# AdaLN modulation moved from broadcast rows to per-partition columns, applied after the transpose of the normalised input, with the first blocks transposed early

A Trainium2 kernel in Tile, reviewed for correctness before it was run.

## The reference

~~~python
import jax, jax.numpy as jnp
from jax import lax
import numpy as np
D_MODEL = 1024
BATCH = 1
SEQ = 1024
DEPTH = 2
RET_HEADS = 4
RET_DK = 64
RET_DV = 128
RET_CHUNK = 128
RET_THETA = 10000.0
DSA_HEADS = 8
DSA_KV_HEADS = 2
DSA_DH = 64
DSA_ROT = DSA_DH // 4
ROPE_THETA = 500000.0
IDX_HEADS = 4
IDX_DH = 64
IDX_ROT = IDX_DH // 4
TOPK_MAX = 256
Q_BLOCK = 128
GLA_HEADS = 4
GLA_DK = 64
GLA_DV = 128
GLA_RANK = 16
GLA_TAU = 16.0
GLA_CHUNK = 64
N_BRANCH = 3
RMS_EPS = 1e-6
RET_W = RET_HEADS * RET_DV
DSA_W = DSA_HEADS * DSA_DH
GLA_W = GLA_HEADS * GLA_DV
IN_SPLITS = (
    ("ret_q", RET_HEADS * RET_DK), ("ret_k", RET_HEADS * RET_DK),
    ("ret_v", RET_W), ("ret_g", RET_W),
    ("dsa_q", DSA_W), ("dsa_k", DSA_KV_HEADS * DSA_DH), ("dsa_v", DSA_KV_HEADS * DSA_DH),
    ("dsa_g", DSA_W),
    ("idx_q", IDX_HEADS * IDX_DH), ("idx_k", IDX_DH), ("idx_w", IDX_HEADS),
    ("gla_q", GLA_HEADS * GLA_DK), ("gla_k", GLA_HEADS * GLA_DK),
    ("gla_v", GLA_W), ("gla_g", GLA_W), ("gla_a", GLA_RANK),
    ("merge", N_BRANCH * D_MODEL),
)
IN_WIDTH = sum(w for _, w in IN_SPLITS)
kernel_name = "hybrid_retention_dsa_gla_gated_merge"
def rms_norm(x, gain=None):
    xf = x.astype(jnp.float32)
    y = xf * lax.rsqrt(jnp.mean(xf * xf, axis=-1, keepdims=True) + RMS_EPS)
    if gain is not None:
        y = y * gain.astype(jnp.float32)
    return y.astype(x.dtype)
def split_proj(p):
    bounds = np.cumsum([w for _, w in IN_SPLITS])[:-1].tolist()
    parts = jnp.split(p, bounds, axis=-1)
    return {name: t for (name, _), t in zip(IN_SPLITS, parts)}
def rope(x, pos, rot_dim, theta):
    half = rot_dim // 2
    freqs = theta ** (-jnp.arange(half, dtype=jnp.float32) * 2.0 / rot_dim)
    ang = pos.astype(jnp.float32)[..., None] * freqs
    cos = jnp.cos(ang)[:, :, None, :]
    sin = jnp.sin(ang)[:, :, None, :]
    xf = x.astype(jnp.float32)
    x1 = xf[..., :half]
    x2 = xf[..., half:rot_dim]
    out = jnp.concatenate([x1 * cos - x2 * sin, x2 * cos + x1 * sin, xf[..., rot_dim:]], axis=-1)
    return out.astype(x.dtype)
def retention(q, k, v, pos):
    dt = v.dtype
    B, S, H, dk = q.shape
    dv = v.shape[-1]
    C = RET_CHUNK
    n = S // C
    q = rope(q, pos, dk, RET_THETA).astype(jnp.float32) * (dk ** -0.5)
    k = rope(k, pos, dk, RET_THETA).astype(jnp.float32)
    v = v.astype(jnp.float32)
    log_g = jnp.log1p(-jnp.exp2(-5.0 - jnp.arange(H, dtype=jnp.float32)))
    idx = jnp.arange(C, dtype=jnp.float32)
    rel = idx[:, None] - idx[None, :]
    decay = jnp.where(rel >= 0, jnp.exp(log_g[:, None, None] * jnp.maximum(rel, 0.0)), 0.0)
    qc = q.reshape(B, n, C, H, dk)
    kc = k.reshape(B, n, C, H, dk)
    vc = v.reshape(B, n, C, H, dv)
    scores = jnp.einsum('bnihd,bnjhd->bnhij', qc, kc) * decay
    o_intra = jnp.einsum('bnhij,bnjhe->bnihe', scores, vc)
    to_end = jnp.exp((C - 1 - idx)[:, None] * log_g[None, :])
    kv = jnp.einsum('bnjhd,bnjhe->bnhde', kc * to_end[None, None, :, :, None], vc)
    chunk_decay = jnp.exp(C * log_g)[None, :, None, None]
    def step(state, kv_n):
        return chunk_decay * state + kv_n, state
    _, prev = lax.scan(step, jnp.zeros((B, H, dk, dv), jnp.float32), jnp.moveaxis(kv, 1, 0))
    prev = jnp.moveaxis(prev, 0, 1)
    q_dec = qc * jnp.exp((idx + 1.0)[:, None] * log_g[None, :])[None, None, :, :, None]
    o_cross = jnp.einsum('bnihd,bnhde->bnihe', q_dec, prev)
    return (o_intra + o_cross).reshape(B, S, H, dv).astype(dt)
def gla(q, k, v, log_a):
    dt = v.dtype
    B, S, H, dk = q.shape
    dv = v.shape[-1]
    C = GLA_CHUNK
    n = S // C
    q = q.astype(jnp.float32) * (dk ** -0.5)
    k = k.astype(jnp.float32)
    v = v.astype(jnp.float32)
    log_a = log_a.astype(jnp.float32)
    causal = jnp.tril(jnp.ones((C, C), bool))
    def to_chunks(t):
        return jnp.moveaxis(t.reshape(B, n, C, H, t.shape[-1]), 1, 0)
    def step(state, inp):
        qn, kn, vn, an = inp
        bcum = jnp.cumsum(an, axis=1)
        diff = bcum[:, :, None] - bcum[:, None, :]
        w = jnp.exp(jnp.where(causal[None, :, :, None, None], diff, -jnp.inf))
        attn = jnp.einsum('bihd,bjhd,bijhd->bhij', qn, kn, w)
        o = (jnp.einsum('bhij,bjhe->bihe', attn, vn)
             + jnp.einsum('bihd,bhde->bihe', qn * jnp.exp(bcum), state))
        b_last = bcum[:, -1]
        new = (jnp.exp(b_last)[..., None] * state
               + jnp.einsum('bjhd,bjhe->bhde', kn * jnp.exp(b_last[:, None] - bcum), vn))
        return new, o
    _, o = lax.scan(step, jnp.zeros((B, H, dk, dv), jnp.float32),
                    (to_chunks(q), to_chunks(k), to_chunks(v), to_chunks(log_a)))
    return jnp.moveaxis(o, 0, 1).reshape(B, S, H, dv).astype(dt)
def dsa_attention(q, k, v, q_idx, k_idx, w_idx, pos):
    B, S, H, dh = q.shape
    KV = k.shape[2]
    G = H // KV
    topk = min(TOPK_MAX, S // 4)
    QB = Q_BLOCK
    nb = S // QB
    q = rope(q, pos, DSA_ROT, ROPE_THETA)
    k = rope(k, pos, DSA_ROT, ROPE_THETA)
    q_idx = rope(q_idx, pos, IDX_ROT, ROPE_THETA)
    k_idx_f = rope(k_idx[:, :, None], pos, IDX_ROT, ROPE_THETA)[:, :, 0].astype(jnp.float32)
    w_f = w_idx.astype(jnp.float32) * (IDX_HEADS ** -0.5)
    key_pos = jnp.arange(S)
    def blockify(t):
        return jnp.moveaxis(t.reshape(B, nb, QB, *t.shape[2:]), 1, 0)
    def one_block(inp):
        qb, qib, wb, tb = inp
        s = jnp.einsum('bqhd,bsd->bqhs', qib.astype(jnp.float32), k_idx_f) * (IDX_DH ** -0.5)
        score = jnp.einsum('bqh,bqhs->bqs', wb, jax.nn.relu(s))
        visible = key_pos[None, :] <= tb[:, None]
        score = jnp.where(visible[None], score, -jnp.inf)
        _, sel = lax.top_k(score, topk)
        valid = sel <= tb[None, :, None]
        ks = jax.vmap(lambda kk, ii: kk[ii])(k, sel)
        vs = jax.vmap(lambda vv, ii: vv[ii])(v, sel)
        qg = qb.reshape(B, QB, KV, G, dh)
        logits = jnp.einsum('bqngd,bqknd->bqngk', qg, ks).astype(jnp.float32) * (dh ** -0.5)
        logits = jnp.where(valid[:, :, None, None, :], logits, -jnp.inf)
        p = jax.nn.softmax(logits, axis=-1).astype(vs.dtype)
        o = jnp.einsum('bqngk,bqknd->bqngd', p, vs)
        return o.reshape(B, QB, H * dh)
    t_blocks = jnp.arange(S).reshape(nb, QB)
    out = lax.map(one_block, (blockify(q), blockify(q_idx), blockify(w_f), t_blocks))
    return jnp.moveaxis(out, 0, 1).reshape(B, S, H * dh)
def setup_inputs(seed: int = 0) -> dict:
    key = jax.random.key(seed)
    ks = jax.random.split(key, 16)
    D = D_MODEL
    nrm = jax.random.normal
    x = nrm(ks[0], (BATCH, SEQ, D), jnp.float32)
    c = nrm(ks[1], (BATCH, D), jnp.float32)
    positions = (jnp.arange(SEQ, dtype=jnp.int32)[None, :]
                 + jax.random.randint(ks[2], (BATCH, 1), 0, 4096, dtype=jnp.int32))
    ada_w = nrm(ks[3], (DEPTH, D, 3 * D), jnp.float32) * (0.1 * D ** -0.5)
    ada_b = nrm(ks[4], (DEPTH, 3 * D), jnp.float32) * 0.02
    pre_norm = 1.0 + 0.05 * nrm(ks[5], (DEPTH, D), jnp.float32)
    post_norm = 1.0 + 0.05 * nrm(ks[6], (DEPTH, D), jnp.float32)
    w_in = nrm(ks[7], (DEPTH, D, IN_WIDTH), jnp.float32) * (D ** -0.5)
    gla_w_lr = nrm(ks[8], (DEPTH, GLA_RANK, GLA_HEADS * GLA_DK), jnp.float32) * (GLA_RANK ** -0.5)
    gla_b_lr = 0.1 * nrm(ks[9], (DEPTH, GLA_HEADS * GLA_DK), jnp.float32)
    w_br_ret = nrm(ks[10], (DEPTH, RET_W, D), jnp.float32) * (RET_W ** -0.5)
    w_br_dsa = nrm(ks[11], (DEPTH, DSA_W, D), jnp.float32) * (DSA_W ** -0.5)
    w_br_gla = nrm(ks[12], (DEPTH, GLA_W, D), jnp.float32) * (GLA_W ** -0.5)
    w_out = nrm(ks[13], (DEPTH, D, D), jnp.float32) * (D ** -0.5)
    return {"x": x, "c": c, "positions": positions, "ada_w": ada_w, "ada_b": ada_b,
            "pre_norm": pre_norm, "post_norm": post_norm, "w_in": w_in,
            "gla_w_lr": gla_w_lr, "gla_b_lr": gla_b_lr, "w_br_ret": w_br_ret,
            "w_br_dsa": w_br_dsa, "w_br_gla": w_br_gla, "w_out": w_out}
def reference(x, c, positions, ada_w, ada_b, pre_norm, post_norm, w_in, gla_w_lr, gla_b_lr,
              w_br_ret, w_br_dsa, w_br_gla, w_out):
    B, S, D = x.shape
    c_act = jax.nn.silu(c)
    for l in range(DEPTH):
        mod = c_act @ ada_w[l] + ada_b[l]
        shift, scale, gate = jnp.split(mod, 3, axis=-1)
        h = rms_norm(x, pre_norm[l]) * (1.0 + scale[:, None]) + shift[:, None]
        p = split_proj(h @ w_in[l])
        ret = retention(p["ret_q"].reshape(B, S, RET_HEADS, RET_DK),
                        p["ret_k"].reshape(B, S, RET_HEADS, RET_DK),
                        p["ret_v"].reshape(B, S, RET_HEADS, RET_DV), positions)
        ret = rms_norm(ret).reshape(B, S, RET_W) * jax.nn.silu(p["ret_g"])
        dsa = dsa_attention(p["dsa_q"].reshape(B, S, DSA_HEADS, DSA_DH),
                            p["dsa_k"].reshape(B, S, DSA_KV_HEADS, DSA_DH),
                            p["dsa_v"].reshape(B, S, DSA_KV_HEADS, DSA_DH),
                            p["idx_q"].reshape(B, S, IDX_HEADS, IDX_DH),
                            p["idx_k"], p["idx_w"], positions)
        dsa = dsa * jax.nn.silu(p["dsa_g"])
        log_a = jax.nn.log_sigmoid((p["gla_a"] @ gla_w_lr[l] + gla_b_lr[l]).astype(jnp.float32)) / GLA_TAU
        gl = gla(p["gla_q"].reshape(B, S, GLA_HEADS, GLA_DK),
                 p["gla_k"].reshape(B, S, GLA_HEADS, GLA_DK),
                 p["gla_v"].reshape(B, S, GLA_HEADS, GLA_DV),
                 log_a.reshape(B, S, GLA_HEADS, GLA_DK))
        gl = rms_norm(gl).reshape(B, S, GLA_W) * jax.nn.silu(p["gla_g"])
        g = jax.nn.sigmoid(p["merge"]).reshape(B, S, N_BRANCH, D)
        y = (g[:, :, 0] * (ret @ w_br_ret[l])
             + g[:, :, 1] * (dsa @ w_br_dsa[l])
             + g[:, :, 2] * (gl @ w_br_gla[l]))
        y = y @ w_out[l]
        x = x + gate[:, None] * rms_norm(y, post_norm[l])
    return x
_drawn_inputs = setup_inputs
def setup_inputs(seed=0):
    import zlib
    import numpy as np
    out = dict(_drawn_inputs(seed))
    spreads = {}
    factors = {'pre_norm': 5.45,
     'post_norm': 8.0,
     'gla_w_lr': 7.748,
     'gla_b_lr': 49.143,
     'w_br_dsa': 5.296}
    for name, (base, spread) in spreads.items():
        noise = np.random.default_rng([zlib.crc32(name.encode()), seed]).standard_normal(out[name].shape)
        drawn = base * np.exp(spread * noise) if base else spread * noise
        out[name] = __import__('jax').numpy.asarray(drawn.astype(out[name].dtype))
    for name, factor in factors.items():
        out[name] = (out[name] * factor).astype(out[name].dtype)
    return out
~~~

## The kernel before

This version passed the check below.

Parts that the change does not touch are left out, as marked.

~~~python
import math
from contextlib import ExitStack
from functools import partial
from itertools import zip_longest
import concourse.bass as bass
import concourse.tile as tile
from concourse import mybir
from concourse._compat import with_exitstack
FT = mybir.dt.float32
FR = mybir.dt.float32r
BF = mybir.dt.bfloat16
U8 = mybir.dt.uint8
I32 = mybir.dt.int32
AF = mybir.ActivationFunctionType
OP = mybir.AluOpType
S = 1024
TOPK = 256
D = 1024
NB = 8
DEPTH = 2
INW = 7764
EPS = 1e-6
C_RQ, C_RK, C_RV, C_RG = 0, 256, 512, 1024
C_DQ, C_DK, C_DG = 1536, 2048, 2304
C_IQ, C_GQ, C_GK, C_GV, C_GG, C_GA, C_MG = 2816, 3140, 3396, 3652, 4164, 4676, 4692
RELEASE = (None, None, 0, 2, 4, 6, 8, 10, 12, 14, 16, 19, 22, 25, 28, 31)
AHEAD = 2
PB = 4
LEVELS = (32, 16, 8, 4, 2, 1)
INVIS = -1e38
TAKEN = -3e38
NEG = -1e30
TWO_PI = 2.0 * math.pi
# ... lines 34 to 36 left out
MAGIC = 12582912.0
PI_LO = 3.1415925
K_FR, K_ID, K_HS, K_DEC, K_QD, K_TE, K_CD, K_SEL, K_CAU, K_END = 0, 40, 168, 170, 682, 938, 942, 944, 1008, 1136
def make_consts():
# ... lines 41 to 54 left out
    c[:, K_SEL:K_SEL + 64] = 0.5 * (np.arange(128)[:, None] % 64 == np.arange(64)[None, :])
    c[:, K_ID:K_ID + 128] = i == j
    c[:64, K_HS], c[64:, K_HS + 1] = 1, 1
    m = np.zeros((128, 512), np.float32)
    jj = np.arange(128)
    for n, h in enumerate(LEVELS):
        sec = np.array([p for p in range(128) if (p // h) % 2])
        m[:, n * 64:(n + 1) * 64] = (jj[:, None] // (2 * h) == sec[None, :] // (2 * h)) & ((jj[:, None] // h) % 2 == 0)
# ... lines 63 to 65 left out
def tile_trunk(ctx: ExitStack, tc: tile.TileContext, x, c, positions, ada_w, ada_b, pre_norm, post_norm,
# ... lines 67 to 69 left out
    V, A, G, T, SY = nc.vector, nc.scalar, nc.gpsimd, nc.tensor, nc.sync
    PS = bass.MemoryType.PSUM
    def tap(name, ap):
        if dbg and name in dbg:
            SY.dma_start(dbg[name], ap)
    consts = ctx.enter_context(tc.tile_pool(name="consts", bufs=1))
    hpool = ctx.enter_context(tc.tile_pool(name="hpool", bufs=1))
    ring = ctx.enter_context(tc.tile_pool(name="ring", bufs=4))
    small = ctx.enter_context(tc.tile_pool(name="small", bufs=1))
    dram = ctx.enter_context(tc.tile_pool(name="dram", bufs=1, space=bass.MemoryType.DRAM))
    psum = ctx.enter_context(tc.tile_pool(name="psum", bufs=1, space=PS))
    def pool(name, bufs=1, side=None):
        return tc.alloc_tile_pool(name=name, bufs=bufs, side=side, reuse_waits="tile")
    turn = {"acc": 0, "tp": 0, "o": 0, "sc": 0}
    own = {"acc": 1, "tp": 2, "o": 1, "sc": 2}
    spare = {"x": "acc", "y": "acc"}
    def bank(tag):
        extra = [e for e in sorted(spare) if spare[e] == tag]
        n = turn[tag] = (turn[tag] + 1) % (own[tag] + len(extra))
        if n < len(extra):
            return psum.tile([128, 512], FT, tag=extra[n], bufs=1, name=tag)
        return psum.tile([128, 512], FT, tag=tag, bufs=own[tag], name=tag)
    def acc():
        return bank("acc")
    def tpp():
        return bank("tp")
    def otp():
        return bank("o")
    def scp():
        return bank("sc")
    kc = consts.tile([128, K_CAU], FT, name="kc")
    km = consts.tile([128, 512], U8, name="km")
    ident = kc[:, K_ID:K_ID + 128]
    negh = consts.tile([128, 32], FT, name="negh")
    V.memset(negh, -0.5)
    halfpi = consts.tile([128, 1], FT, name="halfpi")
    V.memset(halfpi, math.pi / 2)
    cau_bf = consts.tile([128, 256], BF, name="cau_bf")
    cau_inv = consts.tile([128, 128], FT, name="cau_inv")
    sn = consts.tile([128, NB, 40], FT, name="sn")
    nsn = consts.tile([128, NB, 40], FT, name="nsn")
    cs = consts.tile([128, NB, 40], FT, name="cs")
    hTh = hpool.tile([128, 8, S], FR, name="hTh")
    hTl = hpool.tile([128, 8, S], FR, name="hTl")
    yscr = dram.tile([2, 8, 128, S], FT, name="yscr")
    xscr = dram.tile([NB, 128, D], FT, name="xscr")
    mscr = dram.tile([8, 128, S], FT, name="mscr")
    gscr = dram.tile([NB, 128, 512], FT, name="gscr")
    rows = dram.tile([DEPTH, 3, D], FT, name="rows")
    def rsq(dst, ssq, n, mul, eps):
        G.tensor_scalar(dst, ssq, mul, eps, op0=OP.mult, op1=OP.add)
        G.tensor_tensor(out=dst, in0=dst, in1=negh[:, :n], op=OP.pow)
    ones = consts.tile([128, 128], FT, name="ones")
    V.memset(ones, 1.0)
    runs = consts.tile([128, 256], BF, name="runs")
    V.memset(runs, 1.0)
    V.memset(runs.rearrange("p (c t) -> p c t", t=64)[:, :, 0:1], 0.0)
    th = consts.tile([128, 8], FT, name="th")
    p0 = pool("p0")
    pxt = pool("pxt")
    px = pool("px")
    paw = pool("paw")
    SY.dma_start(kc[:, :K_DEC], kconst[:, :K_DEC])
    ct = p0.tile([128, 8], FT, name="ct")
    SY.dma_start(ct, c.rearrange("o (k p) -> p (o k)", p=128), allow_slow_non_contiguous=True)
    A.activation(th, ct, AF.Tanh, scale=0.5)
    V.scalar_tensor_tensor(th, th, 1.0, ct, op0=OP.add, op1=OP.mult)
    V.tensor_scalar(th, th, 0.5, None, op0=OP.mult)
    def wload(src, segs, nk=8):
        got = []
        for q in range(nk // 2):
            raw = ring.tile([128, 2, 256], FT, tag="raw", bufs=3, name="raw")
            off = 0
            for c0, n in segs:
                SY.dma_start(raw[:, :, off:off + n],
                             src[q * 256:(q + 1) * 256, c0:c0 + n].rearrange("(k p) n -> p k n", p=128))
                off += n
            hi = ring.tile([128, 2, 256], FR, tag="whi", bufs=10, name="whi")
            lo = ring.tile([128, 2, 256], FR, tag="wlo", bufs=10, name="wlo")
            A.copy(hi[:, :, :off], raw[:, :, :off])
            G.tensor_sub(lo[:, :, :off], raw[:, :, :off], hi[:, :, :off].bitcast(FT))
            got += [(hi[:, j], lo[:, j]) for j in range(2)]
        return got
    def wtiles(pl, width, tag, nk=8):
        return [(pl.tile([128, 2, width], FR, name=f"{tag}h{q}"), pl.tile([128, 2, width], FR, name=f"{tag}l{q}"))
                for q in range(nk // 2)]
    def wfill(got, src, parts):
        for q, (hi, lo) in enumerate(got):
            at = 0
            for segs in parts:
                raw = ring.tile([128, 2, 256], FT, tag="raw", bufs=3, name="raw")
                off = 0
                for c0, n in segs:
                    SY.dma_start(raw[:, :, off:off + n],
                                 src[q * 256:(q + 1) * 256, c0:c0 + n].rearrange("(k p) n -> p k n", p=128))
                    off += n
                o_ = slice(at, at + off)
                A.copy(hi[:, :, o_], raw[:, :, :off])
                G.tensor_sub(lo[:, :, o_], raw[:, :, :off], hi[:, :, o_].bitcast(FT))
                at += off
        return got
    def wkeep(pl, src, parts, tag, nk=8):
        return by_k(wfill(wtiles(pl, sum(n for segs in parts for _, n in segs), tag, nk), src, parts))
    def by_k(tiles):
        return [(hi[:, j], lo[:, j]) for hi, lo in tiles for j in range(2)]
    def wide(src, c0, kept):
        got = []
        for k in range(8):
            raw = ring.tile([128, 512], FT, tag="raw", bufs=3, name="raw")
            SY.dma_start(raw, src[k * 128:(k + 1) * 128, c0:c0 + 512])
            if k < 8 - len(kept):
                hi = ring.tile([128, 512], FR, tag="whi", bufs=10, name="whi")
                lo = ring.tile([128, 512], FR, tag="wlo", bufs=10, name="wlo")
            else:
                hi, lo = kept[k - 8]
            A.copy(hi, raw)
            G.tensor_sub(lo, raw, hi.bitcast(FT))
            got.append((hi, lo))
        return got
    def mm3(ps, ah, al, bh, bl, start, stop):
        T.matmul(ps, ah, bh, start=start, stop=False)
        T.matmul(ps, ah, bl, start=False, stop=False)
        T.matmul(ps, al, bh, start=False, stop=stop)
    def nat(w, p, n):
        ps = acc()
        for k in range(8):
            hi, lo = w[k]
            mm3(ps[:, :n], hTh[:, k, p * 128:(p + 1) * 128], hTl[:, k, p * 128:(p + 1) * 128],
                hi[:, :n], lo[:, :n], k == 0, k == 7)
        return ps
    def trans(w, cb, hf):
        ps = acc()
        cs_ = slice(cb * 128, (cb + 1) * 128)
        hs = slice(hf * 512, (hf + 1) * 512)
        for k in range(8):
            hi, lo = w[k]
            mm3(ps, hi[:, cs_], lo[:, cs_], hTh[:, k, hs], hTl[:, k, hs], k == 0, k == 7)
        return ps
    def blk(p):
        return slice(p * 128, (p + 1) * 128)
    def make_h(pl, b, ht, rS):
        G.tensor_add(ht[:, 0:512], ht[:, 0:512], rS[:, 0:512])
        V.tensor_add(ht[:, 512:D], ht[:, 512:D], rS[:, 512:D])
        tap(f"h{b}", ht)
        for hf in range(2):
            ps = tpp()
            for k in range(4):
                T.transpose(ps[:, blk(k)], ht[:, blk(hf * 4 + k)], ident)
            ks = slice(hf * 4, hf * 4 + 4)
            pv = ps.rearrange("p (k n) -> p k n", k=4)
            A.copy(hTh[:, ks, blk(b)], pv)
            V.tensor_sub(hTl[:, ks, blk(b)], pv, hTh[:, ks, blk(b)].bitcast(FT))
    def load_row(pl, l, i, tag):
        t = pl.tile([128, D], FT, tag=tag, bufs=1, name=tag)
        SY.dma_start(t, row_of(rows[l, i, :]))
        return t
    def rope16(pl, X, nh, b):
        t = pl.tile([128, nh, 2, 8], FT, tag="rt16", bufs=2, name="rt16")
        def tb(tab):
            return tab[:, b, None, 32:40].to_broadcast([128, nh, 8])
        G.tensor_mul(t[:, :, 0, :], X[:, :, 8:16], tb(nsn))
        G.tensor_mul(t[:, :, 1, :], X[:, :, 0:8], tb(sn))
# ... lines 232 to 234 left out
    def to_br(wn, brh, brl, kb0, p):
        ps = tpp()
        for s in range(2):
            T.transpose(ps[:, blk(s)], wn[:, blk(s)], ident)
        pv = ps[:, :256].rearrange("p (k n) -> p k n", k=2)
        A.copy(brh[:, kb0:kb0 + 2, blk(p)], pv)
        V.tensor_sub(brl[:, kb0:kb0 + 2, blk(p)], pv, brh[:, kb0:kb0 + 2, blk(p)].bitcast(FT))
    def gates(pl, wG, cb, hf, nb=4):
        gp = trans(wG, cb, hf)
        t = pl.tile([128, 512], FT, tag="mt", bufs=nb, name="mt")
        A.activation(t, gp, AF.Tanh, scale=0.5)
        return t
    def branch(wB, cb, hf, brh, brl, blocks=False):
        zp = acc()
        cs_ = slice(cb * 128, (cb + 1) * 128)
        cut = (slice(None), slice(hf * 4, hf * 4 + 4) if blocks else slice(hf * 512, (hf + 1) * 512))
        zo = zp.rearrange("p (b n) -> p b n", b=4) if blocks else zp
        for k in range(4):
            hi, lo = wB[k]
# ... lines 254 to 256 left out
    def merge(pl, l, i, wbr, brh, brl, dst, nb=4):
        for dp in range(4):
# ... lines 259 to 261 left out
            for cb in range(2):
                for hf in range(2):
                    z = branch(wB, cb, hf, brh, brl)
                    u = pl.tile([128, 512], FT, tag="mu", bufs=2, name="mu")
                    mm = V.scalar_tensor_tensor(u, ts[cb * 2 + hf], 1.0, z, op0=OP.add, op1=OP.mult)
                    marks.setdefault(i, mm)
                    SY.dma_start(dst[dp * 2 + cb, :, hf * 512:(hf + 1) * 512], u)
    def cond_part(pl, l, part, cg):
        gain = {1: pre_norm, 2: post_norm}.get(part)
        c0 = part * D + cg * 256
        a_ = pl.tile([128, 256], FT, tag="ca", bufs=2, name="ca")
        for q in range(4):
            raw = pl.tile([128, 2, 256], FT, tag="craw", bufs=2, name="craw")
            SY.dma_start(raw, ada_w[l, q * 256:(q + 1) * 256, c0:c0 + 256].rearrange("(k p) n -> p k n", p=128))
            for j in range(2):
                t_ = th[:, q * 2 + j:q * 2 + j + 1]
                if q or j:
                    V.scalar_tensor_tensor(a_, raw[:, j, :], t_, a_, op0=OP.mult, op1=OP.add)
                else:
                    V.tensor_scalar(a_, raw[:, j, :], t_, None, op0=OP.mult)
        ps = tpp()
        T.matmul(ps[0:1, 0:256], ones[:, 0:1], a_, start=True, stop=True)
        b_ = pl.tile([1, 256], FT, tag="cb", bufs=2, name="cb")
        SY.dma_start(b_, ada_b[l:l + 1, c0:c0 + 256])
        V.scalar_tensor_tensor(b_, ps[0:1, 0:256], 1.0 if part == 1 else 0.0, b_, op0=OP.add, op1=OP.add)
        if part:
            g_ = pl.tile([1, 256], FT, tag="cg", bufs=2, name="cg")
            SY.dma_start(g_, gain[l:l + 1, cg * 256:(cg + 1) * 256])
            V.tensor_mul(b_, b_, g_)
        SY.dma_start(rows[l, part:part + 1, cg * 256:(cg + 1) * 256], b_)
    def first_set(l):
        pki = pool(f"pki{l}", side="right")
        return pki, wkeep(pki, w_in[l], [[(C_IQ, 256)], [(C_IQ + 256, 68), (C_GA, 16)]], "wI")
    pi = paw.tile([128, NB], I32, name="pi")
    SY.dma_start(pi, positions.rearrange("o (b p) -> p (o b)", p=128), allow_slow_non_contiguous=True)
    pf = paw.tile([128, NB], FT, name="pf")
    V.tensor_copy(pf, pi)
    ang = paw.tile([128, NB, 40], FT, name="ang")
    V.tensor_tensor(out=ang, in0=pf[:, :, None].to_broadcast([128, NB, 40]),
                    in1=kc[:, None, K_FR:K_FR + 40].to_broadcast([128, NB, 40]), op=OP.mult)
    kk = paw.tile([128, NB, 40], FT, name="kk")
    V.tensor_scalar(kk, ang, 1.0 / TWO_PI, None, op0=OP.mult)
    V.tensor_scalar(kk, kk, MAGIC, None, op0=OP.add)
    V.tensor_scalar(kk, kk, MAGIC, None, op0=OP.subtract)
    for cc in (RC1, RC2, RC3):
        V.scalar_tensor_tensor(ang, kk, -cc, ang, op0=OP.mult, op1=OP.add)
    V.tensor_scalar(ang, ang, PI_LO, -PI_LO, op0=OP.min, op1=OP.max)
    A.activation(sn, ang, AF.Sin)
    A.activation(ang, ang, AF.Abs)
    A.activation(cs, ang, AF.Sin, bias=halfpi, scale=-1.0)
    V.tensor_scalar(nsn, sn, -1.0, None, op0=OP.mult)
    def make_r(pl, xt, rA):
        ht = pl.tile([128, D], FT, tag="hht", bufs=2, name="hht")
        ss = pl.tile([128, 1], FT, tag="hss", bufs=2, name="hss")
        A.activation(ht, xt, AF.Square, accum_out=ss)
        rr = pl.tile([128, 1], FT, tag="hrr", bufs=2, name="hrr")
        rsq(rr, ss, 1, 1.0 / D, EPS)
        V.scalar_tensor_tensor(ht, xt, rr, rA, op0=OP.mult, op1=OP.mult)
        return ht
    def row_of(ap):
        return bass.AP(tensor=ap.tensor, offset=ap.offset, ap=[[0, 128], [1, D]])
    def row3(r):
        return kc[0:3, K_ID + r:K_ID + r + 1].to_broadcast([3, 128])
    halves = [slice(0, 512), slice(512, D)]
    rA = p0.tile([128, D], FT, name="rA")
    rS = p0.tile([128, D], FT, name="rS")
    gA = p0.tile([128, D], FT, name="gA")
    aS = p0.tile([128, 512], FT, name="aS")
    r3 = p0.tile([3, D], FT, name="r3")
    SY.dma_start(r3[0:2], ada_b[0:1, 0:2 * D].rearrange("o (r d) -> (o r) d", r=2))
    SY.dma_start(r3[2:3], pre_norm[0:1])
    xs = []
    def load_x(b):
        xs.append(pxt.tile([128, D], FT, tag="xt", bufs=3, name="xt"))
        SY.dma_start(xs[b], x[0, b * 128:(b + 1) * 128, :])
    for s in halves:
        pG = scp()
        T.matmul(pG, row3(2), r3[:, s], start=True, stop=True)
        A.copy(gA[:, s], pG)
    s0, s1 = halves
    pA = (acc(), acc())
    pS = (tpp(), tpp())
    def ada_sum(part, ps):
        for k in range(8):
            aw = paw.tile([128, D], FT, tag="aw", bufs=8, name="aw")
            got = SY.dma_start(aw, ada_w[0, k * 128:(k + 1) * 128, part * D:(part + 1) * D])
            T.matmul(ps[1], th[:, k:k + 1].to_broadcast([128, 128]), aw[:, s1], start=k == 0, stop=False)
            if k:
                V.scalar_tensor_tensor(aS, aw[:, s0], th[:, k:k + 1], aS, op0=OP.mult, op1=OP.add)
            else:
                V.tensor_scalar(aS, aw[:, s0], th[:, 0:1], None, op0=OP.mult)
        for hf, s in enumerate(halves):
            T.matmul(ps[hf], row3(part), r3[:, s], start=hf == 0, stop=hf == 1)
        T.matmul(ps[0], ones, aS, start=False, stop=True)
        return got
    got = ada_sum(1, pA)
    for s, ps in zip(halves, pA):
        V.scalar_tensor_tensor(rA[:, s], ps, 1.0, gA[:, s], op0=OP.add, op1=OP.mult)
    with tc.issue_after(got.ins):
        load_x(0)
        nxt = first_set(0)
    got = ada_sum(0, pS)
    with tc.issue_after(got.ins):
        load_x(1)
        load_x(2)
        SY.dma_start(kc[:, K_DEC:], kconst[:, K_DEC:K_CAU])
        kcau = paw.tile([128, 128], FT, name="kcau")
        SY.dma_start(kcau, kconst[:, K_CAU:])
        kmf = paw.tile([128, 512], FT, name="kmf")
        SY.dma_start(kmf, kmask)
    V.tensor_copy(km, kmf)
    V.memset(cau_bf[:, 0:128], 0.0)
    V.tensor_scalar(cau_bf[:, 128:256], kcau, NEG, None, op0=OP.mult)
    V.tensor_scalar(cau_inv, kcau, INVIS, None, op0=OP.mult)
    hts = [make_r(px, xs[0], rA)]
    for s, ps in zip(halves, pS):
        A.copy(rS[:, s], ps)
    hts += [make_r(px, xs[1], rA)]
    tap("sn", sn)
    tap("cs", cs)
    paw.release()
    for b in range(NB):
        if b > 2:
            load_x(b)
        if b > 1:
            hts.append(make_r(px, xs[b], rA))
        make_h(px, b, hts[b], rS)
    px.release()
    pxt.release()
    p0.release()
    for l in range(depth):
        wl = w_in[l]
        marks.clear()
        ga = small.tile([128, NB, 16], FT, name="ga")
        psc = pool(f"psc{l}")
        mk = [cau_bf[:, 128:256], cau_bf] + [psc.tile([128, (i + 1) * 128], FT, name=f"mk{i}") for i in range(2, NB)]
        pki, wI = nxt
        pk = pool(f"pk{l}", side="right")
        ksh = pk.tile([128, S], FR, name="ksh")
        ksl = pk.tile([128, S], FR, name="ksl")
        qst = pk.tile([128, NB - 2, 4, 128], FR, name="qst")
        wts = pk.tile([128, NB, 4], FT, name="wts")
        pr = pool(f"pr{l}")
        pi_ = pool(f"pi{l}")
        def idx_proj(p):
            ps = nat(wI, p, 340)
            n_ = pi_.tile([128, 340], FT, tag="in", bufs=3, name="in")
            A.copy(n_, ps[:, :340])
            X = n_[:, 0:320].rearrange("p (h d) -> p h d", d=64)
            rope16(pi_, X, 5, p)
            V.tensor_scalar(wts[:, p, :], n_[:, 320:324], 0.0625, None, op0=OP.mult)
            V.tensor_copy(ga[:, p, :], n_[:, 324:340])
            h2 = pi_.tile([128, 2, 64], FT, tag="ih2", bufs=3, name="ih2")
            V.tensor_copy(h2, n_[:, None, 256:320].to_broadcast([128, 2, 64]))
            ps3 = tpp()
            T.transpose(ps3[:, 0:128], h2.rearrange("p a d -> p (a d)"), ident)
            A.copy(ksh[:, blk(p)], ps3[:, 0:128])
            V.tensor_sub(ksl[:, blk(p)], ps3[:, 0:128], ksh[:, blk(p)].bitcast(FT))
            if p < 2:
                return
            X = X[:, 0:4, :]
            hl = pi_.tile([128, 4, 2, 64], FT, tag="ihl", bufs=2, name="ihl")
            V.tensor_copy(hl[:, :, 0, :].bitcast(FR), X)
            V.tensor_sub(hl[:, :, 1, :], X, hl[:, :, 0, :])
            ps2 = tpp()
            for h in range(4):
                T.transpose(ps2[:, blk(h)], hl[:, h].rearrange("p a d -> p (a d)"), ident)
            A.copy(qst[:, p - 2], ps2.rearrange("p (h n) -> p h n", h=4))
        def idx_scores(i):
            w = mk[i]
            N = (i + 1) * 128
            for c0 in range(0, N, 512):
                n = min(512, N - c0)
                for h in range(4):
                    ps = otp() if h == 3 else scp()
                    T.matmul(ps[:, :n], qst[:, i - 2, h], ksh[:, c0:c0 + n], start=True, stop=False)
                    T.matmul(ps[:, :n], qst[:, i - 2, h], ksl[:, c0:c0 + n], start=False, stop=True)
                    r = pi_.tile([128, 512], FT, tag="tr", bufs=4, name="tr")
                    A.activation(r[:, :n], ps[:, :n], AF.Relu)
                    wh = wts[:, i, h:h + 1]
                    if h:
                        V.scalar_tensor_tensor(w[:, c0:c0 + n], r[:, :n], wh, w[:, c0:c0 + n],
                                               op0=OP.mult, op1=OP.add)
                    else:
                        V.tensor_scalar(w[:, c0:c0 + n], r[:, :n], wh, None, op0=OP.mult)
            V.tensor_add(w[:, N - 128:N], w[:, N - 128:N], cau_inv)
# ... lines 448 to 456 left out
        vo = pr.tile([128, NB, 512], FT, name="vo")
        ssq = prb.tile([128, NB, 4], FT, name="ssq")
        rr = prb.tile([128, NB, 4], FT, name="rr")
        qzs = [prb.tile([128, 2, 2, 128], FT, name=f"qz{i}") for i in range(2)]
        sts = [[prb.tile([128, 256], FT, name=f"st{g}{i}") for i in range(2)] for g in range(2)]
        for t_ in qzs + sts[0] + sts[1]:
            G.memset(t_, 0.0)
        te = kc[:, K_TE:K_TE + 4, None].to_broadcast([128, 4, 64])
        def ret_v():
            wv = wide(wl, C_RV, [])
            for p in range(NB):
                A.copy(vo[:, p, :], nat(wv, p, 512))
        def ret_qk(wq, p):
            ps = nat(wq, p, 512)
            pv = ps.rearrange("p (h a d) -> p h a d", h=8, a=2)
            ra = pr.tile([128, 8, 2, 32], FT, tag="ra", bufs=2, name="ra")
            rb = pr.tile([128, 8, 2, 32], FT, tag="rb", bufs=2, name="rb")
# ... lines 474 to 484 left out
            kd = prb.tile([128, 4, 64], FT, tag="kd", bufs=2, name="kd")
# ... lines 486 to 491 left out
            kT = prb.tile([128, 2, 128], FT, tag="kT", bufs=2, name="kT")
            A.copy(kT, tq[:, 256:512].rearrange("p (g n) -> p g n", g=2))
            qd = None
            if p:
                qd = prb.tile([128, 2, 128], FT, tag="qd", bufs=2, name="qd")
                V.tensor_mul(qd, qv, kc[:, K_QD:K_QD + 256].rearrange("p (g n) -> p g n", g=2))
            return qz, kT, qd, kd
        def ret_scan(p, got):
# ... lines 500 to 504 left out
            at = prb.tile([128, 512], FT, tag="at", bufs=2, name="at")
# ... lines 506 to 530 left out
            sq = prb.tile([128, 128], BF, tag="sq", bufs=1, name="sq")
# ... lines 532 to 535 left out
        def head_gate(pl, wg, p, o2, r2, dst):
            ps = nat(wg, p, 256)
            t = pl.tile([128, 256], FT, tag="gt", bufs=2, name="gt")
# ... lines 539 to 545 left out
        def ret_gate(wg, p):
            ps = nat(wg, p, 512)
            t = pr.tile([128, 512], FT, tag="ra", bufs=2, name="gt")
# ... lines 549 to 570 left out
        brh = br.tile([128, 4, S], FR, name="brh")
        brl = br.tile([128, 4, S], FR, name="brl")
# ... lines 573 to 581 left out
        def gla_proj(g, pl):
            aT = pl.tile([16, S], FT, tag="qT", name="aT")
# ... lines 584 to 588 left out
            bc = pl.tile([128, S], FT, tag="bc", name="bc")
            mab = pv[g].tile([128, 2, S], FT, tag="vo", name="mab")
            mn, ab = mab[:, 0, :], mab[:, 1, :]
            if g == 0:
                wlr = pg.tile([16, 256], FT, name="wlr")
                SY.dma_start(wlr, gla_w_lr[l])
                blr = pg.tile([128, 2], FT, name="blr")
# ... lines 596 to 612 left out
            qT = pl.tile([128, S], FT, tag="qT", name="qT")
            kT = pl.tile([128, S], FT, tag="kT", name="kT")
            vo = pv[g].tile([128, NB, 256], FT, tag="vo", name="vo")
            eb = pl.tile([128, 16], FT, tag="eb", name="eb")
# ... lines 617 to 626 left out
        def gla_scan(g, got, between=()):
# ... lines 628 to 630 left out
            ssq = pg.tile([128, NB, 2], FT, name=f"gssq{g}")
            rr = pg.tile([128, NB, 2], FT, name=f"grr{g}")
            st = None
            for qq in range(4):
# ... lines 635 to 637 left out
                for n, h in enumerate(LEVELS):
                    e = pg.tile([128, 256], FT, tag="e", bufs=2, name="e")
                    nn = 256 // (2 * h)
                    def hv(ap, a):
                        return ap.rearrange("p (n a h) -> p n a h", a=2, h=h)[:, :, a, :]
                    ref = hv(bq, 0)[:, :, h - 1:h].to_broadcast([128, nn, h])
# ... lines 644 to 651 left out
                qk = pg.tile([128, 256], FT, tag="qk", bufs=1, name="qk")
                G.tensor_mul(qk, qT[:, qs], kT[:, qs])
                qe = pg.tile([128, 256], FT, tag="qe", bufs=1, name="qe")
                A.activation(qe, bq, AF.Exp, scale=1.0 / 16)
                G.tensor_mul(qe, qe, qT[:, qs])
                kd = pg.tile([128, 256], FT, tag="kd", bufs=1, name="kd")
# ... lines 658 to 662 left out
                for p2 in range(2):
# ... lines 664 to 669 left out
                    kn = pg.tile([128, 128], FT, tag="kn", bufs=1, name="kn")
                    A.copy(kn, ps2[:, 0:128])
                    sts = [st]
                    for c in range(2):
# ... lines 674 to 680 left out
                        sn_ = pg.tile([128, 128], FT, tag="st", bufs=4, name="st")
# ... lines 682 to 711 left out
                    sq = pg.tile([128, 128], BF, tag="sq", bufs=1, name="sq")
# ... lines 713 to 717 left out
            return rr
        def gla_gate(g, vo, rr):
            wg = wload(wl, [(C_GG + g * 256, 256)])
            for p in range(NB):
                head_gate(p1, wg, p, vo[:, p, :], rr[:, p, :], vo[:, p, :])
        gl_ = []
        ats = [pg.tile([128, 2, 128], FT, name=f"ats{i}") for i in range(2)]
        XK = pg.tile([128, 6, 256], FT, name="XK")
        XQ = pg.tile([128, 6, 2, 128], FT, name="XQ")
# ... lines 727 to 740 left out
        for cq in range(2):
            wg = wload(wl, [(C_DG + cq * 256, 256)])
            for p in range(NB):
                ps = nat(wg, p, 256)
                t = p1.tile([128, 256], FT, tag="dgt", bufs=2, name="dgt")
# ... lines 746 to 752 left out
        brh = br.tile([128, 4, S], FR, name="brh")
        brl = br.tile([128, 4, S], FR, name="brl")
# ... lines 755 to 765 left out
        qn_ = [po.tile([128, 4, 512], FT, tag="q", bufs=4, name="qo") for _ in range(2)]
# ... lines 767 to 769 left out
        def qo_t():
            qt_.append([po.tile([128, 4, 512], FR, tag="q", bufs=4, name=n_) for n_ in ("qoh", "qol")])
        qo_t()
        pmk = pool(f"pmk{l}", side="right")
        mb = mk[:2] + [pmk.tile([128, (i + 1) * 128], BF, name=f"mb{i}") for i in range(2, NB)]
        def topk(i):
            for _ in range(TOPK // 8):
                m8 = psc.tile([128, 8], FT, tag="m8", bufs=2, name="m8")
# ... lines 778 to 788 left out
        kth = pd.tile([128, 2, S], FR, name="kth")
        ktl = pd.tile([128, 2, S], FR, name="ktl")
        v2 = pd.tile([128, NB, 2, 2, 64], FR, name="v2")
        den = pd.tile([128, NB, 8], FT, name="den")
        pe = pool(f"pe{l}", side="right")
        wk = wload(wl, [(C_DK, 256)])
        for p in range(NB):
            ps = nat(wk, p, 256)
            kn = pe.tile([128, 2, 64], FT, tag="kn", bufs=2, name="kn")
# ... lines 798 to 802 left out
            k2 = pe.tile([128, 2, 2, 64], FT, tag="k2", bufs=2, name="k2")
# ... lines 804 to 810 left out
        for cq in range(2):
            wq = wload(wl, [(C_DQ + cq * 256, 256)])
            for p in range(NB):
                ps = nat(wq, p, 256)
                X = qo(p)[:, cq * 256:(cq + 1) * 256]
# ... lines 816 to 819 left out
        def queries(i, n):
            qn = qo(i).rearrange("p (h d) -> p h d", d=64)[:, n * 4:n * 4 + 4, :]
            hl = pb.tile([128, 4, 2, 64], FT, tag="qhl", bufs=1, name="qhl")
# ... lines 823 to 827 left out
            qs_ = pb.tile([128, 4, 128], FR, tag="qs", bufs=2, name="qs")
            A.copy(qs_, ps.rearrange("p (h n) -> p h n", h=4))
            return qs_
        def logits(i, n, hp, qs_):
            N = (i + 1) * 128
            Ps = []
            both = pb.tile([128, S], FT, tag="P", bufs=PB, name="P") if N <= 512 else None
            for g in (2 * hp, 2 * hp + 1):
                P = both[:, (g % 2) * 512:] if N <= 512 else pb.tile([128, S], FT, tag="P", bufs=PB, name="P")
                mx = pb.tile([128, 2], FT, tag="mx", bufs=8, name="mx")
# ... lines 838 to 851 left out
        def probs_t(Ps, k0, kn):
# ... lines 853 to 857 left out
            pth = pb.tile([128, 512], FR, tag="pth", bufs=2, name="pth")
            ptl = pb.tile([128, 512], FR, tag="ptl", bufs=2, name="ptl")
# ... lines 860 to 862 left out
        def values(i, n, hp, Ps):
# ... lines 864 to 878 left out
            ot = pb.tile([128, 256], FT, tag="ot", bufs=2, name="ot")
# ... lines 880 to 882 left out
            rd = pb.tile([128, 2], FT, tag="rd", bufs=2, name="rd")
# ... lines 884 to 888 left out
            if hp:
                gt = pb.tile([128, 256], FT, tag="gt", bufs=1, name="gt")
# ... lines 891 to 897 left out
        def turned(i, ps):
            h_, l_ = qt_[i // 4]
            A.copy(h_[:, i % 4, :], ps)
            V.tensor_sub(l_[:, i % 4, :], ps, h_[:, i % 4, :].bitcast(FT))
        firsts = []
# ... lines 903 to 905 left out
        def ahead(u):
# ... lines 907 to 909 left out
            return logits(i, n, hp, cur["q"])
        ready, held = [], PB
        for u, un in enumerate(units):
            while u + len(ready) < len(units):
                need = 1 if units[u + len(ready)][0] < 4 else 2
                if held < need or len(ready) > AHEAD:
                    break
                held -= need
                ready.append((need, ahead(u + len(ready))))
            need, Ps = ready.pop(0)
            values(*un, Ps)
            held += need
            if u % 4 == 1 and 0 < un[0] < 5:
                turned(un[0] - 1, flip(un[0] - 1, tpp()))
        ends = [flip(i, (tpp, tpp, scp, scp)[i - 4]()) for i in range(4, NB)]
        qo_t()
        for i in range(4, NB):
            turned(i, ends[i - 4])
        for j in range(16):
# ... lines 929 to 931 left out
            with ExitStack() as es:
                if RELEASE[j] is not None:
                    es.enter_context(tc.issue_after(firsts[RELEASE[j]].ins))
                t = gates(pt, wG, j % 2, hf, 2)
            SY.dma_start(mscr[d, :, hf * 512:(hf + 1) * 512], t)
        spare.update(x="acc", y="acc")
        pt.release()
        pd.release()
        pb.release()
        pmk.release()
        pwa = pool(f"pwa{l}")
        wt = [[tuple(pwa.tile([128, 512], FR, name=f"wO1{q}{n_}") for n_ in "hl") for q in range(4)]]
        pm = pool(f"pq{l}")
        us = [[pm.tile([128, 512], FT, name=f"ul{i}{j}") for j in range(3)] for i in range(3)]
        wB = {dp: wtiles(pm, 256, f"wB{dp}", 4) for dp in (1, 2, 3, 0)}
        dst = [[t.rearrange("p b (k n) -> p k b n", k=4) for t in hl] for hl in qt_]
        for dp in range(4):
            wfill(wB[dp], w_br_dsa[l], [[(dp * 256, 256)]])
        order = [(0, dp) for dp in range(4)] + [(1, dp) for dp in (3, 0, 2, 1)]
        wO, n_ = [], 0
        for hf, dp in order:
            hs = slice(hf * 512, (hf + 1) * 512)
            if (hf, dp) == order[4]:
                wO.append(wide(w_out[l], 0, wt[0]))
            for cb in range(2):
                d = dp * 2 + cb
                u = []
                for i in range(3):
                    ut = us[i][n_ % 3]
                    SY.dma_start(ut, (mscr if i == 2 else yscr[i])[d, :, hs])
                    u.append(ut)
                n_ += 1
                t = u[2]
                (V if n_ % 4 == 0 else G).tensor_add(u[0], u[0], u[1])
                z = branch(by_k(wB[dp]), cb, 0, *dst[hf], True)
                V.scalar_tensor_tensor(t, t, 1.0, z, op0=OP.add, op1=OP.mult)
                V.tensor_add(t, t, u[0])
                A.copy(hTh[:, d, hs], t)
                V.tensor_sub(hTl[:, d, hs], t, hTh[:, d, hs].bitcast(FT))
        tap("yT", hTh.bitcast(FT))
        pm.release()
        po.release()
        last = l == depth - 1
        pw = pool(f"pw{l}")
        xts, rG = [pw.tile([128, D], FT, name=f"xt{i}") for i in range(2)], pw.tile([128, D], FT, name="rG")
        y3s = [pw.tile([128, 512], FT, name=f"y3{i}") for i in range(2)]
        wt += [[tuple(pw.tile([128, 512], FR, name=f"wO{c_}{q}{n_}") for n_ in "hl") for q in range(4)] for c_ in (3, 2)]
        wO.append(wide(w_out[l], 512, wt[2] + wt[1]))
        SY.dma_start(rG, row_of(rows[l, 2, :]))
        if not last:
            rA, rS = load_row(pw, l + 1, 1, "rA"), load_row(pw, l + 1, 0, "rS")
            nxt = first_set(l + 1)
        for p in range(NB):
            xt = xts[p % 2]
            SY.dma_start(xt, x[0, p * 128:(p + 1) * 128, :] if l == 0 else xscr[p])
            ss = pw.tile([128, 2], FT, tag="yss", bufs=2, name="yss")
            yp = (acc(), scp())
            for hf in range(2):
                for k in range(8):
                    mm3(yp[hf], hTh[:, k, blk(p)], hTl[:, k, blk(p)], *wO[hf][k], k == 0, k == 7)
                A.activation(otp(), yp[hf], AF.Square, accum_out=ss[:, hf:hf + 1])
                V.tensor_mul(y3s[hf], yp[hf], rG[:, halves[hf]])
            s1 = pw.tile([128, 1], FT, tag="ys1", bufs=2, name="ys1")
            V.tensor_add(s1, ss[:, 0:1], ss[:, 1:2])
            rsq(s1, s1, 1, 1.0 / D, 4 * EPS)
            for hs, y3 in zip(halves, y3s):
                V.scalar_tensor_tensor(xt[:, hs], y3, s1, xt[:, hs], op0=OP.mult, op1=OP.add)
                if last:
                    SY.dma_start(out[0, p * 128:(p + 1) * 128, hs], xt[:, hs])
            if not last:
                SY.dma_start(xscr[p], xt)
                make_h(pw, p, make_r(pw, xt, rA), rS)
        pw.release()
        pwa.release()
_INS = ["x", "c", "positions", "ada_w", "ada_b", "pre_norm", "post_norm", "w_in", "gla_w_lr", "gla_b_lr",
        "w_br_ret", "w_br_dsa", "w_br_gla", "w_out"]
def kernel(**inputs):
    import numpy as np
    import concourse.bacc as bacc
    from concourse.bass_utils import run_bass_kernel_spmd
    nc = bacc.Bacc("TRN2", target_bir_lowering=False, num_devices=1, dynamic_dma_scratch_size=1024)
    arrays, args = {}, []
    kconst, kmask = make_consts()
    data = [(n, np.ascontiguousarray(inputs[n])) for n in _INS] + [("kconst", kconst), ("kmask", kmask)]
    for name, a in data:
        arrays[f"in_{name}"] = a
        args.append(nc.dram_tensor(f"in_{name}", a.shape, mybir.dt.from_np(a.dtype), kind="ExternalInput").ap())
    args.append(nc.dram_tensor("out_0", (1, S, D), FT, kind="ExternalOutput").ap())
    with tile.TileContext(nc, schedule_with_timeline_sim=True) as tc:
        tile_trunk(tc, *args)
    res = run_bass_kernel_spmd(nc, [arrays], core_ids=[0])
    return res.results[0]["out_0"]
~~~

## The change

The pre-norm gain, scale and shift become [128, 8] columns that are applied once the normalised activations are already transposed, so they act as per-partition scalars instead of full [128, 1024] broadcast rows. In the prologue the ada sums shrink to one output row, which is turned into columns by K=1 matmuls. Meanwhile blocks 0 to 3 are normalised, transposed and parked in SBUF while the ada weights stream in. At the layer boundary the same columns are loaded straight from `rows`, and the affine work is split between the Vector and Scalar engines.

~~~diff
--- before.py
+++ after.py
@@ -118,9 +118,9 @@
     rows = dram.tile([DEPTH, 3, D], FT, name="rows")
     def rsq(dst, ssq, n, mul, eps):
         G.tensor_scalar(dst, ssq, mul, eps, op0=OP.mult, op1=OP.add)
         G.tensor_tensor(out=dst, in0=dst, in1=negh[:, :n], op=OP.pow)
-    ones = consts.tile([128, 128], FT, name="ones")
+    ones = consts.tile([128, 1], FT, name="ones")
     V.memset(ones, 1.0)
     runs = consts.tile([128, 256], BF, name="runs")
     V.memset(runs, 1.0)
     V.memset(runs.rearrange("p (c t) -> p c t", t=64)[:, :, 0:1], 0.0)
@@ -206,23 +206,33 @@
             mm3(ps, hi[:, cs_], lo[:, cs_], hTh[:, k, hs], hTl[:, k, hs], k == 0, k == 7)
         return ps
     def blk(p):
         return slice(p * 128, (p + 1) * 128)
-    def make_h(pl, b, ht, rS):
-        G.tensor_add(ht[:, 0:512], ht[:, 0:512], rS[:, 0:512])
-        V.tensor_add(ht[:, 512:D], ht[:, 512:D], rS[:, 512:D])
-        tap(f"h{b}", ht)
+    def turn_h(ht, dst):
         for hf in range(2):
             ps = tpp()
             for k in range(4):
                 T.transpose(ps[:, blk(k)], ht[:, blk(hf * 4 + k)], ident)
-            ks = slice(hf * 4, hf * 4 + 4)
-            pv = ps.rearrange("p (k n) -> p k n", k=4)
-            A.copy(hTh[:, ks, blk(b)], pv)
-            V.tensor_sub(hTl[:, ks, blk(b)], pv, hTh[:, ks, blk(b)].bitcast(FT))
-    def load_row(pl, l, i, tag):
-        t = pl.tile([128, D], FT, tag=tag, bufs=1, name=tag)
-        SY.dma_start(t, row_of(rows[l, i, :]))
+            if dst is None:
+                yield ps
+            else:
+                A.copy(dst[:, hf * 512:(hf + 1) * 512], ps)
+                yield dst[:, hf * 512:(hf + 1) * 512]
+    def make_h(pl, b, hf, pt, cA, cS, held=False):
+        v = pl.tile([128, 512], FT, tag="hv", bufs=3, name="hv")
+        for k in range(4):
+            kk_ = slice(hf * 4 + k, hf * 4 + k + 1)
+            if hf and not held:
+                A.activation(v[:, blk(k)], pt[:, blk(k)], AF.Identity, scale=cA[:, kk_], bias=cS[:, kk_])
+            else:
+                V.tensor_scalar(v[:, blk(k)], pt[:, blk(k)], cA[:, kk_], cS[:, kk_], op0=OP.mult, op1=OP.add)
+        ks = slice(hf * 4, hf * 4 + 4)
+        pv = v.rearrange("p (k n) -> p k n", k=4)
+        A.copy(hTh[:, ks, blk(b)], pv)
+        V.tensor_sub(hTl[:, ks, blk(b)], pv, hTh[:, ks, blk(b)].bitcast(FT))
+    def load_col(pl, l, i, tag):
+        t = pl.tile([128, 8], FT, tag=tag, bufs=1, name=tag)
+        SY.dma_start(t, rows[l, i:i + 1, :].rearrange("o (k p) -> p (o k)", p=128), allow_slow_non_contiguous=True)
         return t
     def rope16(pl, X, nh, b):
         t = pl.tile([128, nh, 2, 8], FT, tag="rt16", bufs=2, name="rt16")
         def tb(tab):
@@ -309,62 +319,69 @@
     A.activation(sn, ang, AF.Sin)
     A.activation(ang, ang, AF.Abs)
     A.activation(cs, ang, AF.Sin, bias=halfpi, scale=-1.0)
     V.tensor_scalar(nsn, sn, -1.0, None, op0=OP.mult)
-    def make_r(pl, xt, rA):
+    def make_r(pl, xt):
         ht = pl.tile([128, D], FT, tag="hht", bufs=2, name="hht")
         ss = pl.tile([128, 1], FT, tag="hss", bufs=2, name="hss")
         A.activation(ht, xt, AF.Square, accum_out=ss)
         rr = pl.tile([128, 1], FT, tag="hrr", bufs=2, name="hrr")
         rsq(rr, ss, 1, 1.0 / D, EPS)
-        V.scalar_tensor_tensor(ht, xt, rr, rA, op0=OP.mult, op1=OP.mult)
+        V.tensor_scalar(ht, xt, rr, None, op0=OP.mult)
         return ht
     def row_of(ap):
         return bass.AP(tensor=ap.tensor, offset=ap.offset, ap=[[0, 128], [1, D]])
-    def row3(r):
-        return kc[0:3, K_ID + r:K_ID + r + 1].to_broadcast([3, 128])
     halves = [slice(0, 512), slice(512, D)]
-    rA = p0.tile([128, D], FT, name="rA")
-    rS = p0.tile([128, D], FT, name="rS")
-    gA = p0.tile([128, D], FT, name="gA")
-    aS = p0.tile([128, 512], FT, name="aS")
-    r3 = p0.tile([3, D], FT, name="r3")
-    SY.dma_start(r3[0:2], ada_b[0:1, 0:2 * D].rearrange("o (r d) -> (o r) d", r=2))
-    SY.dma_start(r3[2:3], pre_norm[0:1])
+    HOLD = 4
+    cG, cA, cS = (p0.tile([128, 8], FT, name=n_) for n_ in ("cG", "cA", "cS"))
+    cB = p0.tile([128, 2, 8], FT, name="cB")
+    def small_col(dst, src):
+        SY.dma_start(dst, src.rearrange("o (k p) -> p (o k)", p=128), allow_slow_non_contiguous=True)
     xs = []
     def load_x(b):
         xs.append(pxt.tile([128, D], FT, tag="xt", bufs=3, name="xt"))
         SY.dma_start(xs[b], x[0, b * 128:(b + 1) * 128, :])
-    for s in halves:
-        pG = scp()
-        T.matmul(pG, row3(2), r3[:, s], start=True, stop=True)
-        A.copy(gA[:, s], pG)
-    s0, s1 = halves
-    pA = (acc(), acc())
-    pS = (tpp(), tpp())
-    def ada_sum(part, ps):
+    aS = p0.tile([128, 512], FT, name="aS")
+    def ada_col(part, halves_ps):
+        s0, s1 = halves
         for k in range(8):
-            aw = paw.tile([128, D], FT, tag="aw", bufs=8, name="aw")
+            aw = paw.tile([128, D], FT, tag="aw", bufs=6, name="aw")
             got = SY.dma_start(aw, ada_w[0, k * 128:(k + 1) * 128, part * D:(part + 1) * D])
-            T.matmul(ps[1], th[:, k:k + 1].to_broadcast([128, 128]), aw[:, s1], start=k == 0, stop=False)
+            T.matmul(halves_ps[1][0:1, :], th[:, k:k + 1], aw[:, s1], start=k == 0, stop=k == 7)
             if k:
                 V.scalar_tensor_tensor(aS, aw[:, s0], th[:, k:k + 1], aS, op0=OP.mult, op1=OP.add)
             else:
                 V.tensor_scalar(aS, aw[:, s0], th[:, 0:1], None, op0=OP.mult)
-        for hf, s in enumerate(halves):
-            T.matmul(ps[hf], row3(part), r3[:, s], start=hf == 0, stop=hf == 1)
-        T.matmul(ps[0], ones, aS, start=False, stop=True)
+        T.matmul(halves_ps[0][0:1, :], ones, aS, start=True, stop=True)
+        row = p0.tile([1, D], FT, tag="row", bufs=1, name="row")
+        for ps, s in zip(halves_ps, halves):
+            V.tensor_copy(row[:, s], ps[0:1, :])
+        pc = scp()
+        for c in range(8):
+            T.matmul(pc[:, c:c + 1], row[:, blk(c)], ones[0:1, :], start=True, stop=True)
+        V.tensor_add(cB[:, part, :], cB[:, part, :], pc[:, 0:8])
         return got
-    got = ada_sum(1, pA)
-    for s, ps in zip(halves, pA):
-        V.scalar_tensor_tensor(rA[:, s], ps, 1.0, gA[:, s], op0=OP.add, op1=OP.mult)
+    early = []
+    def turn_early(b):
+        if b > 2:
+            load_x(b)
+        xT = px.tile([128, D], FT, tag="xT", bufs=HOLD, name="xT")
+        early.append(list(turn_h(make_r(px, xs[b]), xT)))
+    for b in range(3):
+        load_x(b)
+    for r in range(2):
+        small_col(cB[:, r, :], ada_b[0:1, r * D:(r + 1) * D])
+    small_col(cG, pre_norm[0:1])
+    for b in range(3):
+        turn_early(b)
+    got = ada_col(1, (acc(), acc()))
+    V.scalar_tensor_tensor(cA, cB[:, 1, :], 1.0, cG, op0=OP.add, op1=OP.mult)
     with tc.issue_after(got.ins):
-        load_x(0)
         nxt = first_set(0)
-    got = ada_sum(0, pS)
+    turn_early(3)
+    got = ada_col(0, (acc(), otp()))
+    V.tensor_copy(cS, cB[:, 0, :])
     with tc.issue_after(got.ins):
-        load_x(1)
-        load_x(2)
         SY.dma_start(kc[:, K_DEC:], kconst[:, K_DEC:K_CAU])
         kcau = paw.tile([128, 128], FT, name="kcau")
         SY.dma_start(kcau, kconst[:, K_CAU:])
         kmf = paw.tile([128, 512], FT, name="kmf")
@@ -372,21 +389,16 @@
     V.tensor_copy(km, kmf)
     V.memset(cau_bf[:, 0:128], 0.0)
     V.tensor_scalar(cau_bf[:, 128:256], kcau, NEG, None, op0=OP.mult)
     V.tensor_scalar(cau_inv, kcau, INVIS, None, op0=OP.mult)
-    hts = [make_r(px, xs[0], rA)]
-    for s, ps in zip(halves, pS):
-        A.copy(rS[:, s], ps)
-    hts += [make_r(px, xs[1], rA)]
     tap("sn", sn)
     tap("cs", cs)
     paw.release()
     for b in range(NB):
-        if b > 2:
+        if b >= HOLD:
             load_x(b)
-        if b > 1:
-            hts.append(make_r(px, xs[b], rA))
-        make_h(px, b, hts[b], rS)
+        for hf, pt in enumerate(early[b] if b < HOLD else turn_h(make_r(px, xs[b]), None)):
+            make_h(px, b, hf, pt, cA, cS, b < HOLD)
     px.release()
     pxt.release()
     p0.release()
     for l in range(depth):
@@ -978,9 +990,9 @@
         wt += [[tuple(pw.tile([128, 512], FR, name=f"wO{c_}{q}{n_}") for n_ in "hl") for q in range(4)] for c_ in (3, 2)]
         wO.append(wide(w_out[l], 512, wt[2] + wt[1]))
         SY.dma_start(rG, row_of(rows[l, 2, :]))
         if not last:
-            rA, rS = load_row(pw, l + 1, 1, "rA"), load_row(pw, l + 1, 0, "rS")
+            cA, cS = load_col(pw, l + 1, 1, "cA"), load_col(pw, l + 1, 0, "cS")
             nxt = first_set(l + 1)
         for p in range(NB):
             xt = xts[p % 2]
             SY.dma_start(xt, x[0, p * 128:(p + 1) * 128, :] if l == 0 else xscr[p])
@@ -999,9 +1011,10 @@
                 if last:
                     SY.dma_start(out[0, p * 128:(p + 1) * 128, hs], xt[:, hs])
             if not last:
                 SY.dma_start(xscr[p], xt)
-                make_h(pw, p, make_r(pw, xt, rA), rS)
+                for hf, pt in enumerate(turn_h(make_r(pw, xt), None)):
+                    make_h(pw, p, hf, pt, cA, cS)
         pw.release()
         pwa.release()
 _INS = ["x", "c", "positions", "ada_w", "ada_b", "pre_norm", "post_norm", "w_in", "gla_w_lr", "gla_b_lr",
         "w_br_ret", "w_br_dsa", "w_br_gla", "w_out"]
~~~

## The check

The check is the build for the chip, then a run in the instruction-level simulator with its race detector on. The run must end, and the outputs must be finite and agree with the reference within bounds. The ways it can end:

A. it passes
B. a data race: two accesses to the same memory (SBUF, PSUM or DRAM) that nothing orders, a PSUM bank conflict among them
C. a semaphore race: a wait that different increments can meet, or an increment or clear that is not ordered with a wait and can change what the wait sees
D. deadlock or hang: instructions wait on each other for ever, whether the build finds the cycle, the simulator stops, or the run times out
E. NaN or inf turns up in an output or on the way
F. wrong values: finite, but they differ from the reference by more than the check allows
G. a read of memory that was never written or still holds another tile's data, or an access out of bounds
H. the build refuses the kernel: no space, an operand or instruction that the hardware rules do not allow, or a check of the builder such as low-precision accumulation
I. the chip stops the program with an error

## The review, before the run

**SBUF space.** This deserves the first look, because `px` gains four `xT` tiles and three `hv` tiles.
- Per partition, consts is about 10144 B, hpool 65536, ring 47104 and small 512.
- `p0` is 6336, `pxt` 12288, `px` 30848 (8192 + 16384 + 6144 + 128) and `paw` 29760 with `aw` at `bufs=6`. `pki0` on the right is 21760.
- The sum is 224288 B. Active SBUF of 224 KiB less the 1024 B scratch leaves 228352, so it fits.
- The old end-of-layer phase (`pwa`, `pw`, `pki`) already needed about 227712 B. The new `pw` drops two 4 KiB rows and adds 6 KiB.
- `hv` is first requested after `paw.release()`. `small.tile(... name="ga")` was already first requested after pools above it had closed, so late growth of a lower pool is handled.

**Slots.**
- `xT` has 4 slots for exactly 4 tiles, since `turn_early` runs for b = 0..3.
- `xt` has 3 slots. x3 takes x0's slot, whose last reader is the earlier `make_r`.
- `hht` (2), `hv` (3), `aw` (6) and `row` (1) each have every accessor in code before the next claimant's first write.
- The `issue_after(got.ins)` edges point only to earlier DMAs. No cycle appears.

**PSUM.**
- The first `ada_col` takes tags `y` and `acc`; the second takes `x` and `o`; `pc` uses `sc` and the transposes use `tp`. Each accumulation group has its own bank.
- The rotation of `acc` shifts by one. `bank` works from any phase, and the consecutive `acc` calls of the prologue still get different banks.
- The eight matmuls into `pc[:, c:c+1]` each have `start=True`. By the Trainium skill's PSUM page this clears bits over the bank but leaves data, so all eight columns survive.
- `turn_h(..., None)` is lazy. Each `ps` is consumed by `make_h` before the generator resumes, and one engine alone reads each `pt`.
- For the held blocks `list(...)` drains the generator, so both halves of `xT` are written.

**Layout.**
- `T.transpose(ps[:, blk(k)], ht[:, blk(hf * 4 + k)], ident)` puts feature (4hf+k)·128+p on partition p. `cA[:, hf*4+k]`, loaded by `"o (k p) -> p (o k)"`, holds the same feature.
- `row[:, blk(c)]` times `ones[0:1, :]` gives row[128c+p] on partition p, which agrees.
- Merging `o` of stride 3072 in `ada_b` is legal because its size is 1. The old `(o r) d` view of `ada_b` relied on that too.

**Values.**
- `cB[:, 1]` is the scale bias plus sum and `cA = (1 + scale) * gain`. `cS` is the shift.
- For layer 1, `rows` part 1 already contains (1 + scale)·gain and part 0 the shift, as `cond_part` writes them.
- The order (x·rr)·cA + cS matches the old arithmetic up to rounding.
- The hi/lo split now starts from SBUF `v`, with the same formula.

**Operands.**
- `V.tensor_scalar` reads at most one PSUM tensor plus pointer scalars.
- `AF.Identity` with pointer `scale` and `bias` is within what the Trainium skill's ScalarE page allows.
- The `V.tensor_sub` inputs both start at partition 0.
- fp32 matmuls with M=1, or with K=1 and N=1, break no stated rule.

**Uninitialised reads.** `ps[0:1, :]` is fully written, `pc[:, 0:8]` is fully written, `v` gets all four blocks, and `ident` lies below `K_DEC` in the first `kc` load.

**Ordering.** `aS`, `cB` and `row` are reused through tracked tiles. `hTh[:, ks, blk(p)]` at the layer end is overwritten only after block p's matmuls, on which the new values depend.

**Least trusted.** `ones` shrinks to [128, 1], and a use in the omitted lines could need more columns. The visible use in `cond_part` takes only `ones[:, 0:1]`. Next comes rounding that flips a top-k choice, which the previous version was equally exposed to.

Chances: A 87%, B 1%, C 1%, D 2%, E 1%, F 3%, G 1%, H 4%, I 0%.
Forecast: A.

## The result

The version passed the check. It also gave the right result on a Trainium2 chip.

## Why

The change moves arithmetic without changing the result beyond rounding, and each new buffer's users stand in an order that Tile can enforce.

**Layout.** `T.transpose(ps[:, blk(k)], ht[:, blk(hf * 4 + k)], ident)` puts feature (4·hf + k)·128 + p on partition p. `make_h` reads the column `slice(hf * 4 + k, hf * 4 + k + 1)`.

All sources of the columns use the same numbering. `small_col` and `load_col` use `"o (k p) -> p (o k)"`, and `ada_col` multiplies `row[:, blk(c)]` by `ones[0:1, :]`, so partition p of column c holds row[128·c + p]. Using `k` alone for `kk_`, or swapping `k` and `p` in one rearrange, would have applied gains to wrong features with finite output.

**Order of arithmetic.** `make_r` now ends in `V.tensor_scalar(ht, xt, rr, None, op0=OP.mult)`, and gain and shift follow the transpose. The per-token factor is used before the turn and the per-feature factors after it, each as a per-partition scalar. Using `cA` before the transpose would have indexed tokens.

**Columns of `rows`.** `cond_part` writes part 1 as (1 + scale)·gain, through the added 1.0 and `V.tensor_mul(b_, b_, g_)`. At the layer boundary `cA` is therefore loaded and used as it is. In the prologue `V.scalar_tensor_tensor(cA, cB[:, 1, :], 1.0, cG, op0=OP.add, op1=OP.mult)` builds the same quantity. Repeating that step on the loaded column would have applied the gain twice.

**PSUM.** The long accumulation in `halves_ps[1]` and the single matmul into `halves_ps[0]` sit in different banks: tags `y` and `acc` on the first call, with the short one in `y`, then `x` and `o`. The column matmuls use `sc`.

Eight matmuls with `start=True` share the `pc` bank. The Trainium skill's PSUM page says such a start clears status bits, not data, so earlier columns stay. Had one of these starts fallen in a bank whose accumulation was still open, the next addition there would have overwritten its partial sum.

**Generators.** For held blocks, `list(turn_h(...))` runs both copies into `xT` before anyone reads them. For the others, each `ps` is consumed by `make_h` before the generator resumes. Four held blocks meet `bufs=HOLD` with `HOLD = 4`, so no `xT` slot is recycled.

**Slots.** `load_x(3)` takes the slot of block 0, whose only reader, its `make_r`, is earlier in code. `row` has one slot, and its eight matmul readers precede the second call's first write. `aw` with six slots serves eight tiles per call, each read in its own trip.

**Space.** Counting small tiles as 32 bytes, the prologue takes 224288 bytes per partition, against 228352 if 1024 bytes are reserved. On this count, which takes every pool at its full size at once, the cut from `bufs=8` to `bufs=6` for `aw` is needed: one more 4096-byte tile, from `HOLD = 5` or `bufs=7`, would give 228384. That is arithmetic, not run.

**Not settled.** The pass does not show how close the numbers came to the bound, nor which of these safeguards the simulator exercised tightly. No variant with a part left out is shown.

## On a chip

A simulator pass leaves open how the chip's activation tables and rounding act on values that feed a top-k choice. Here the stated result settles it for one outcome: the version gave the right result on a Trainium2 chip, though no error margin is shown.

## The review in hindsight

The forecast was right. Two steps decided it. One was the layout check, "puts feature (4hf+k)·128+p on partition p", tied to the `"o (k p) -> p (o k)"` view and to the K=1 matmuls. The other was the space sum of 224288 bytes, which included the `xT` and `hv` tiles that a quick reading could miss.

The review also checked that `rows` part 1 "already contains (1 + scale)·gain", the place where a gain could have been applied twice.

It named `ones` as the least trusted place because lines are left out. The visible uses need one column only, and the pass shows that no left-out use was broken. The space paragraph could have said that the margin of about 4,000 bytes is smaller than one more 4096-byte tile, so `HOLD` and the `aw` depth are tied together. That omission did not affect the forecast.

## What to carry to other kernels

When a broadcast row becomes a per-partition column applied after a transpose, write out the feature index on partition p for the transpose, for every load and for every matmul that builds the column, and require one formula for all. Check whether a stored row already holds the combined factor before reusing a formula on it. When tiles are held early, sum every pool alive at that moment and count holders against `bufs`. Before several `start=True` matmuls share a PSUM bank, check that no accumulation is open there in the same quadrants, that their outputs do not overlap, and that other engines' accesses to the bank are ordered against them.
